# A change to a kernel

A Trainium2 kernel in Tile. Each change is traced through the code before it is run; then its result is given, and at the end why.

## The inputs

From the reference program:

~~~python
D_MODEL = 1024
BATCH = 1
SEQ = 1024
DEPTH = 2
CTX_LEN = 256
GRID_W = 64
D_MIX = D_MODEL
EPS = 1e-6
A_HEADS = 4
A_DK = 128
A_DV = 128
A_QK_WIDTH = A_HEADS * A_DK
A_WIDTH = A_HEADS * A_DV
A_CONV = 5
A_CHUNK = 64
B_HEADS = 4
B_NOPE = 64
B_ROPE = 32
B_V = 64
B_Q_LORA = 192
B_KV_LORA = 128
B_WIDTH = B_HEADS * B_V
B_QBLOCK = 128
ROPE_THETA = 10000.0
C_WIDTH = D_MIX - A_WIDTH - B_WIDTH
C_CONV = 3
IN_SIZES = (A_QK_WIDTH, A_QK_WIDTH, A_WIDTH, A_WIDTH, 2 * A_HEADS, 2 * A_HEADS,
            B_Q_LORA, B_KV_LORA + B_ROPE, B_WIDTH,
            C_WIDTH, C_WIDTH, C_WIDTH, C_WIDTH)
N_IN = sum(IN_SIZES)
kernel_name = "hybrid_parallel_heads_dit_block"
F32 = jnp.float32
_drawn_inputs = setup_inputs
def setup_inputs(seed: int = 0) -> dict:
    key = jax.random.key(seed)
    ks = jax.random.split(key, 20)
    nrm = lambda k, shape, s: jax.random.normal(k, shape, F32) * s
    x = nrm(ks[0], (BATCH, SEQ, D_MODEL), 1.0)
    c = nrm(ks[1], (BATCH, D_MODEL), 1.0)
    ctx = nrm(ks[2], (BATCH, CTX_LEN, D_MODEL), 1.0)
    c_ctx = nrm(ks[3], (D_MODEL,), 1.0)
    w_ada = nrm(ks[4], (DEPTH, D_MODEL, 3 * D_MODEL), 0.5 * D_MODEL ** -0.5)
    b_ada = nrm(ks[5], (DEPTH, 3 * D_MODEL), 0.02)
    norm_g = 1.0 + nrm(ks[6], (DEPTH, D_MODEL), 0.1)
    w_in = nrm(ks[7], (DEPTH, D_MODEL, N_IN), D_MODEL ** -0.5)
    gdn_conv = nrm(ks[8], (DEPTH, A_CONV, 2 * A_QK_WIDTH + A_WIDTH), A_CONV ** -0.5)
    gdn_a_log = jnp.log(jax.random.uniform(ks[9], (DEPTH, 2, A_HEADS), F32, 1.0, 16.0))
    dt = jnp.exp(jax.random.uniform(ks[10], (DEPTH, 2, A_HEADS), F32, math.log(1e-3), math.log(1e-1)))
    gdn_dt_bias = dt + jnp.log(-jnp.expm1(-dt))
    gdn_norm_g = 1.0 + nrm(ks[11], (DEPTH, A_DV), 0.1)
    mla_q_norm_g = 1.0 + nrm(ks[12], (DEPTH, B_Q_LORA), 0.1)
    mla_w_qb = nrm(ks[13], (DEPTH, B_Q_LORA, B_HEADS * (B_NOPE + B_ROPE)), B_Q_LORA ** -0.5)
    mla_kv_norm_g = 1.0 + nrm(ks[14], (DEPTH, B_KV_LORA), 0.1)
    mla_w_kvb = nrm(ks[15], (DEPTH, B_KV_LORA, B_HEADS * (B_NOPE + B_V)), B_KV_LORA ** -0.5)
    conv_w = nrm(ks[16], (DEPTH, C_CONV, C_WIDTH), C_CONV ** -0.5)
    w_out = nrm(ks[17], (DEPTH, D_MIX, D_MODEL), D_MIX ** -0.5)
    final_norm_g = 1.0 + nrm(ks[18], (D_MODEL,), 0.1)
    return {"x": x, "c": c, "ctx": ctx, "c_ctx": c_ctx, "w_ada": w_ada, "b_ada": b_ada,
            "norm_g": norm_g, "w_in": w_in, "gdn_conv": gdn_conv, "gdn_a_log": gdn_a_log,
            "gdn_dt_bias": gdn_dt_bias, "gdn_norm_g": gdn_norm_g, "mla_q_norm_g": mla_q_norm_g,
            "mla_w_qb": mla_w_qb, "mla_kv_norm_g": mla_kv_norm_g, "mla_w_kvb": mla_w_kvb,
            "conv_w": conv_w, "w_out": w_out, "final_norm_g": final_norm_g}
def setup_inputs(seed=0):
    import zlib
    import numpy as np
    out = dict(_drawn_inputs(seed))
    spreads = {}
    factors = {'ctx': 4.294,
     'c_ctx': 5.896,
     'gdn_norm_g': 2.864,
     'mla_q_norm_g': 8.0,
     'mla_w_qb': 4.418,
     'mla_kv_norm_g': 8.0}
    for name, (base, spread) in spreads.items():
        noise = np.random.default_rng([zlib.crc32(name.encode()), seed]).standard_normal(out[name].shape)
        drawn = base * np.exp(spread * noise) if base else spread * noise
        out[name] = __import__('jax').numpy.asarray(drawn.astype(out[name].dtype))
    for name, factor in factors.items():
        out[name] = (out[name] * factor).astype(out[name].dtype)
    return out
~~~

## The kernel

This version passes the check below. Parts that the changes do not touch are left out, as marked.

~~~python
from contextlib import ExitStack
import concourse.bass as bass
import concourse.tile as tile
from concourse import mybir
from concourse._compat import with_exitstack
F32 = mybir.dt.float32
F32R = mybir.dt.float32r
ACTF = mybir.ActivationFunctionType
ALU = mybir.AluOpType
AX = mybir.AxisListType
D = 1024
KD = 8
NT = 10
NX = 8
TOK = 1280
# ... lines 16 to 22 stand in the diff
@with_exitstack
def kernel_body(
    ctx: ExitStack,
    tc: tile.TileContext,
    x: bass.AP,
# ... lines 28 to 31 left out
    b_ada: bass.AP,
# ... lines 33 to 45 left out
    cst_in: bass.AP,
    out: bass.AP,
    dbg=None,
):
    nc = tc.nc
    DEPTH = w_ada.shape[0]
# ... lines 52 to 58 stand in the diff
        return sb.tile(shape, dtype, tag=name, name=name, bufs=1)
    def bank():
        return ps.tile([128, 512], F32, tag="b", name="bank", bufs=8)
    def dram(shape, name):
        return dr.tile(shape, F32, tag=name, name=name, bufs=1)
    def dump(name, ap):
        if dbg is not None and name in dbg:
            nc.sync.dma_start(out=dbg[name], in_=ap)
    V, A, P, T, S = nc.vector, nc.scalar, nc.gpsimd, nc.tensor, nc.sync
    def bc(ap, n):
        return ap.unsqueeze(2).to_broadcast([ap.shape[0], ap.shape[1], n])
    def split(raw, hi, lo):
        A.activation(out=hi, in_=raw, func=ACTF.Copy)
        V.tensor_tensor(out=lo, in0=raw, in1=hi.bitcast(F32), op=ALU.subtract)
    def copy_a(out, in_):
        A.activation(out=out, in_=in_, func=ACTF.Copy)
    def mm3(outp, pairs):
        n = len(pairs)
        for q, (lh, rh) in enumerate(pairs):
            T.matmul(outp, lhsT=lh, rhs=rh, start=q == 0, stop=q == n - 1)
    class Sched:
# ... lines 80 to 82 left out
        def add(self, *gens):
            for g in gens:
                self.lanes.append([self.now, g])
        def pool(self, gens, width):
            it = iter(gens)
            def worker():
                for g in it:
                    yield from g
            self.add(*[worker() for _ in range(width)])
        def tick(self, dt):
            self.now += dt
            for lane in list(self.lanes):
                if lane[0] <= self.now:
                    d = next(lane[1], self)
                    if d is self:
                        self.lanes.remove(lane)
                    else:
                        lane[0] = self.now + (3.0 if d is None else d)
        def until(self, cond):
            n = 0
            while not cond():
                self.tick(1.0)
                n += 1
                assert n < 3000
    sch = Sched()
    class Flags(dict):
        def put(self, key, delay=0.0):
# ... lines 110 to 126 stand in the diff
    cx_d = dram([2, 128, TOK], "cx_d")
    bx_d = dram([128, NT, 2, 128], "bx_d")
    mla_d = dram([NT, 128, 352], "mla_d")
    kt_d = dram([NT, 128, 4, 128], "kt_d")
# ... lines 131 to 136 left out
    xs_d = dram([NT, 128, D], "xs_d")
# ... lines 138 to 140 left out
    csl = const([128, KD, 32], "csl")
    gt = {nm: const([128, NT, 8], nm) for nm in ("beta", "gc", "negeg", "bco", "bd", "gtot")}
    beta, gc, negeg, bco, bd, gtot = (gt[k] for k in ("beta", "gc", "negeg", "bco", "bd", "gtot"))
    ab = const([128, NT, 16], "ab")
    ssk = const([128, 4, NT], "ssk")
    ssq = const([128, 4, NT], "ssq")
    rki = const([128, 4, NT], "rki")
    s_1 = const([128, 4, NT], "s_1")
# ... lines 149 to 158 stand in the diff
        S.dma_start(out=rows[68:74], in_=conv_w[l].rearrange("t (b p) -> (t b) p", p=128))
        S.dma_start(out=rows[74:75], in_=gdn_norm_g[l:l + 1])
# ... lines 161 to 172 stand in the diff
            self.pc = None
# ... lines 174 to 214 stand in the diff
                wa = st([128, 4, 256], "P4", name="wa")
# ... lines 216 to 227 stand in the diff
        return x[0, i * 128:(i + 1) * 128, :] if i < NX else ctx_in[0, (i - NX) * 128:(i - NX + 1) * 128, :]
    def alloc_h(g):
        n = GROUPS[g][1]
        if g < 2:
            return tuple(st([128, KD, n], "B16", F32R, name=f"h_{w}") for w in ("hi", "lo"))
        hc = st([128, 2, KD, n], "B16", F32R, name="h_c")
# ... lines 234 to 236 left out
    def load_x(l, i):
        xt = st([128, D], "T5", name="xt")
        S.dma_start(out=xt, in_=x_src(l, i))
        return xt
    def x_norm(xt, dst=None):
        s2 = st([128, 1], "st", name="s2")
        jk = st([128, D], "P4", name="jk")
        A.activation(out=jk, in_=xt, func=ACTF.Square, accum_out=s2)
        P.tensor_scalar(s2, s2, 1.0 / D, EPS, ALU.mult, ALU.add)
        P.tensor_tensor(s2, s2, nhalf[:, 0:1], ALU.pow)
        dst = jk if dst is None else dst
        V.tensor_scalar(dst, xt, s2, None, ALU.mult)
        return dst
    def h_tile(l, i, xn, h):
        y = LY[l]
        t = 1 if i >= NX else 0
        off = i * 128 - GROUPS[grp(i)][0]
        for q in range(2):
            pt = bank()
            for k in range(4):
                T.transpose(pt[:, k * 128:(k + 1) * 128], xn[:, (4 * q + k) * 128:(4 * q + k + 1) * 128], ident)
            hm = st([128, 4, 128], "P2", name="hm")
            for k in range(4):
                kk = 4 * q + k
                A.activation(out=hm[:, k], in_=pt[:, k * 128:(k + 1) * 128], func=ACTF.Identity,
                             scale=y["A2"][:, t, kk:kk + 1], bias=y["B2"][:, t, kk:kk + 1])
# ... lines 263 to 265 left out
            yield 1.0
    pc = bank()
    T.transpose(pc[:, 0:16], crow, ident[0:16, 0:16])
    A.activation(out=csl[:, :, 0:2].rearrange("p k t -> p t k"),
# ... lines 270 to 290 stand in the diff
        S.dma_start(out=wr, in_=w_in[l, :, c0:c0 + 128].rearrange("(k p) f -> p k f", p=128))
        return wr
    def split_w(wr):
        w = st([128, 2, KD, 128], "W8", F32R, name="w")
        split(wr, w[:, 0], w[:, 1])
        return w
    for l in range(DEPTH):
        last = l == DEPTH - 1
        n_act = NX if last else NT
        col = LY[l]["col"]
        S.dma_start(out=dtb[:, 0], in_=gdn_dt_bias[l].rearrange("a b -> (a b)").partition_broadcast(128))
        S.dma_start(out=dtb[:, 1], in_=gdn_a_log[l].rearrange("a b -> (a b)").partition_broadcast(128))
        wm, wmf = [], Flags()
        def load_mla():
            wm.extend(st([128, KD, N_AB], "B16", F32R, name=f"wm_{w}") for w in ("hi", "lo"))
            def get(k2):
                wr = st([128, 2, N_AB], "P4", name="wr")
                S.dma_start(out=wr, in_=w_in[l, 256 * k2:256 * k2 + 256, O_AB:O_AB + N_AB].rearrange("(k p) f -> p k f", p=128))
                return wr
            raws = [get(0), get(1)]
            for k2 in range(4):
                yield 2.0
                kk = slice(2 * k2, 2 * k2 + 2)
                split(raws.pop(0), wm[0][:, kk], wm[1][:, kk])
                if k2 < 2:
                    raws.append(get(k2 + 2))
            wmf.put(0)
# ... lines 318 to 328 left out
        def mla_tile(i):
            off = i * 128 - GROUPS[grp(i)][0]
            h_hi, h_lo = hg[grp(i)]
            pm = bank()
# ... lines 333 to 335 left out
            ml = st([128, 352], "P2", name="ml")
# ... lines 337 to 354 left out
        def gates_():
            A.activation(out=beta, in_=ab[:, :, 0:8], func=ACTF.Exp, scale=-1.0)
            V.tensor_scalar(beta, beta, 1.0, None, ALU.add)
            V.reciprocal(out=beta, in_=beta)
            av = st([128, NT, 8], "sm", name="av")
            e = st([128, NT, 8], "sm", name="e")
            V.tensor_tensor(out=av, in0=ab[:, :, 8:16], in1=dtb[:, 0:1].to_broadcast([128, NT, 8]), op=ALU.add)
            V.tensor_scalar(e, av, -1.0, None, ALU.mult)
            V.tensor_tensor(out=e, in0=e, in1=av, op=ALU.min)
            A.activation(out=e, in_=e, func=ACTF.Exp)
            eal = st([128, 8], "st", name="eal")
            A.activation(out=eal, in_=dtb[:, 1], func=ACTF.Exp)
            zz = st([128, NT, 8], "sm", name="zz")
            V.tensor_scalar(zz, e, 2.0, None, ALU.add)
            V.reciprocal(out=zz, in_=zz)
            V.tensor_tensor(out=zz, in0=zz, in1=e, op=ALU.mult)
            z2 = st([128, NT, 8], "sm", name="z2")
            V.tensor_tensor(out=z2, in0=zz, in1=zz, op=ALU.mult)
            V.tensor_scalar(e, z2, 2.0 / 17, 2.0 / 15, ALU.mult, ALU.add)
            for q in (13, 11, 9, 7, 5, 3, 1):
                V.tensor_tensor(out=e, in0=e, in1=z2, op=ALU.mult)
                V.tensor_scalar(e, e, 2.0 / q, None, ALU.add)
            V.tensor_tensor(out=e, in0=e, in1=zz, op=ALU.mult)
            V.scalar_tensor_tensor(out=e, in0=av, scalar=0.0, in1=e, op0=ALU.max, op1=ALU.add)
            V.scalar_tensor_tensor(out=e, in0=e, scalar=-1.0, in1=eal.unsqueeze(1).to_broadcast([128, NT, 8]),
                                   op0=ALU.mult, op1=ALU.mult)
            yield 12.0
            pg = bank()
            pg3 = pg[:, 0:160].rearrange("p (w i f) -> p w i f", w=2, i=NT)
            T.matmul(pg3[:, 0, :, 0:4], lhsT=cst[:, C_UP:C_UP + 128], rhs=e[:, :, 0:4], start=True, stop=True)
            T.matmul(pg3[:, 0, :, 4:8], lhsT=cst[:, C_LO:C_LO + 128], rhs=e[:, :, 4:8], start=True, stop=True)
            T.matmul(pg3[:, 1], lhsT=cst[:, C_ONE:C_ONE + 128], rhs=e, start=True, stop=True)
            V.tensor_copy(out=gc, in_=pg3[:, 0])
            A.activation(out=gtot, in_=pg3[:, 1], func=ACTF.Exp)
            V.tensor_tensor(out=bd, in0=pg3[:, 1], in1=gc, op=ALU.subtract)
            A.activation(out=bd, in_=bd, func=ACTF.Exp)
            eg = st([128, NT, 8], "sm", name="eg")
            A.activation(out=eg, in_=gc, func=ACTF.Exp)
            V.tensor_scalar(negeg, eg, -1.0, None, ALU.mult)
            yield
            to_rows(gc.rearrange("p a b -> p (a b)"), 0)
            to_rows(eg.rearrange("p a b -> p (a b)"), 1)
        def segs(n_tok):
            return [s for s in SEGS if s[0] < n_tok]
        def parts(n_tok):
            return [(g, t0, n, 2 + t0 if g < 2 else 1030) for g, (t0, n) in enumerate(GROUPS) if t0 < n_tok]
        class Block:
# ... lines 402 to 408 left out
            def mm(self, g):
                t0, n = GROUPS[g]
                pb = bank()
                for q, (wi, hi) in enumerate(((0, 0), (0, 1), (1, 0))):
                    for k in range(KD):
                        T.matmul(pb[:, 0:n], lhsT=self.w[:, wi, k, :], rhs=hg[g][hi][:, k, :], start=q + k == 0, stop=q == 2 and k == KD - 1)
                    sch.tick(0.0034 * n)
                self.ps[g] = pb
# ... lines 417 to 433 left out
        def conv_block(nm, h):
            n_tok = 1024 if (last and nm == "q") else TOK
# ... lines 436 to 459 left out
            def post1(b):
                sg = None
                if nm != "q":
                    sg = st([128, NT, 128], "T5", name="sg")
                ss = ssk if nm == "k" else ssq
                jk = st([128, 128], "h5", name="jk2") if nm != "v" else None
                for g, t0, n, _ in parts(n_tok):
                    pt = bank()
                    i0, m = t0 // 128, n // 128
                    for i in range(m):
                        T.transpose(pt[:, i * 128:(i + 1) * 128], src(i0 + i), ident)
                    p3 = pt[:, 0:n].rearrange("p (i d) -> p i d", i=m)
                    if nm == "v":
                        V.tensor_tensor(out=sg[:, i0:i0 + m], in0=p3, in1=bc(rki[:, h, i0:i0 + m], 128), op=ALU.mult)
                        continue
                    for i in range(m):
                        A.activation(out=jk, in_=pt[:, i * 128:(i + 1) * 128], func=ACTF.Square, accum_out=ss[:, h, i0 + i:i0 + i + 1])
                    if nm == "k":
                        V.tensor_copy(out=sg[:, i0:i0 + m], in_=p3)
                if nm == "k":
                    S.dma_start(out=kt_d[:, :, h, :].rearrange("i p d -> p i d"), in_=sg)
                    P.tensor_scalar(rki[:, h, :], ss[:, h, :], 1.0, EPS, ALU.mult, ALU.add)
                    P.tensor_tensor(rki[:, h, :], rki[:, h, :], half[:, 0:NT], ALU.pow)
                if nm == "v":
                    S.dma_start(out=vr_d[:, :, h, :].rearrange("i p d -> p i d"), in_=sg)
                if nm == "k" and h == 3:
                    r2 = st([128, 4, NT], "h5", name="r2")
                    V.tensor_scalar(r2, ssk, EPS, None, ALU.add)
                    V.reciprocal(out=r2, in_=r2)
                    for d in range(2):
                        V.tensor_tensor(out=bco[:, :, 4 * d:4 * d + 4], in0=beta[:, :, 4 * d:4 * d + 4],
                                        in1=r2.rearrange("p h i -> p i h"), op=ALU.mult)
                    V.tensor_tensor(out=bd, in0=bd, in1=bco, op=ALU.mult)
                    def bco_rows():
                        bt = st([128, 2, NT, 4], "h5", name="bt")
# ... lines 495 to 506 stand in the diff
        def z_block(base, j, dst):
            hold = {}
            def post_g(b, g):
                t0, n = GROUPS[g]
                if "z" not in hold:
                    hold["z"] = st([128, TOK], "T5", name="zs")
                A.activation(out=hold["z"][:, t0:t0 + n], in_=b.ps[g][:, 0:n], func=ACTF.Silu)
                if t0 + n == n_tok_a:
                    S.dma_start(out=dst[j, :, 0:n_tok_a], in_=hold["z"][:, 0:n_tok_a])
            def post0(b):
                for g, _, _, _ in parts(n_tok_a):
# ... lines 518 to 522 left out
        def c_block(j, part):
            hi = 1026 if last else 1286
            def post0(b):
                pr = parts(n_tok_a)
# ... lines 527 to 549 left out
        prepped, based, merged = Flags(), Flags(), Flags()
        def prep(i):
# ... lines 552 to 569 left out
            for bk in range(4):
                r = slice(32 * bk, 32 * bk + 32)
                P.tensor_copy(out=dg[r], in_=M[r, :, r])
            S.dma_start(out=mb_d[i].rearrange("h p c -> p h c"), in_=dg)
            prepped.put(i, 5.0)
        def prep_q(i):
            E = st([128, 4, 128], "P2", name="Eq")
            S.dma_start(out=E, in_=e_d[i])
            yield
            gcb = st([128, 8, 128], "P4", name="gcb")
            P.affine_select(out=gcb[:, 0:4], in_=E, pattern=[[0, 4], [1, 128]], base=0, channel_multiplier=-1,
                            compare_op=ALU.is_ge, fill=0.0)
            P.affine_select(out=gcb[:, 4:8], in_=E, pattern=[[0, 4], [-1, 128]], base=0, channel_multiplier=1,
                            compare_op=ALU.is_ge, fill=0.0)
            yield
            pq = bank()
            q3 = pq.rearrange("p (h f) -> p h f", h=4)
            for h in range(4):
                T.matmul(q3[:, h, :], lhsT=kq("k", h, i), rhs=kq("q", h, i), start=True, stop=True)
            for d in range(2):
# ... lines 590 to 596 stand in the diff
            bb = st([128, 32], "st", name="bb")
            for d in range(2):
                p0 = slice(64 * d, 64 * d + 64)
                S.dma_start(out=Mb[p0].rearrange("p a b -> p (a b)"),
                            in_=mb_d[i0:i0 + 4].rearrange("i h (b r) c -> (i h b) (r c)", b=4))
                S.dma_start(out=bb[p0], in_=row_d[2, 40 * d + 4 * i0:40 * d + 4 * i0 + 16, :].rearrange("q (b c) -> (q b) c", b=4))
            yield 4.0
            L = st([128, 32, 32], "T5", name="L")
            V.tensor_tensor(out=L[0:64], in0=Mb[0:64], in1=bc(bb[0:64], 32), op=ALU.mult)
            V.tensor_tensor(out=L[64:128], in0=Mb[64:128].rearrange("p a b -> p b a"),
                            in1=bb[64:128].unsqueeze(1).to_broadcast([64, 32, 32]), op=ALU.mult)
            N = Mb
            V.memset(N, 0.0)
            V.memset(N.rearrange("p a b -> p (a b)")[:, 0:1024:33], 1.0)
            yield
            for k in range(31, 0, -1):
                w = 32 - k
                pr = st([128, 256], "sm", name="pr")
# ... lines 615 to 622 stand in the diff
            based.put(bt, 4.0)
        def merge(i, bt, tl):
            while not based.ok(bt):
                yield 1.0
            M = st([128, 4, 128], "P2", name="Mm")
            S.dma_start(out=M, in_=mm_d[i])
            tt = st([128, 1152], "T5", name="tt")
# ... lines 630 to 632 left out
            N = st([128, 2, 4, 128], "P4", name="N")
            P.memset(N, 0.0)
# ... lines 635 to 637 left out
            for bk in range(4):
                r = slice(32 * bk, 32 * bk + 32)
                P.tensor_copy(out=N[r, :, :, r], in_=nd[r])
            V.transpose(tt[:, 256:512], tt[:, 0:256])
            P.memset(nt6, 0.0)
# ... lines 643 to 675 left out
            for h in range(4):
                for d in range(2):
                    a, e = 64 * d, 64 * (1 - d)
                    T.matmul(z23[e:e + 64, h, :], lhsT=M[a:a + 64, h, e:e + 64], rhs=nt6[a:a + 64, h, :],
                             start=True, stop=True, tile_position=(a, e))
            A.activation(out=Z2, in_=z23, func=ACTF.Copy, scale=-1.0)
            yield
            n23 = bank()[:, 0:256].rearrange("p (h c) -> p h c", h=4)
            for h in range(4):
                for d in range(2):
                    a, e = 64 * d, 64 * (1 - d)
                    T.matmul(n23[a:a + 64, h, :], lhsT=Z2[e:e + 64, h, :], rhs=N[e:e + 64, d, h, e:e + 64],
                             start=True, stop=True, tile_position=(e, a))
            for d in range(2):
                a, e = 64 * d, 64 * (1 - d)
                copy_a(N[a:a + 64, d, :, e:e + 64], n23[a:a + 64])
            S.dma_start(out=nn_d[i], in_=N)
            merged.put(i, 3.0)
        batches = ((6, 7, 8, 9), (0, 1, 2, 3), (4, 5))
        merges = [merge(i, bt, i - (6, 0, 2)[bt]) for bt in range(3) for i in batches[bt]]
        def run_blocks(blocks, hooks):
            n = len(blocks)
            for q in range(n):
# ... lines 699 to 706 stand in the diff
                    blocks[q + 3].load()
# ... lines 708 to 717 stand in the diff
            wq_r = st([128, 2, 384], "P4", name="wq_r")
            S.dma_start(out=wq_r[:, 0], in_=mla_w_qb[l, 0:128, :])
            S.dma_start(out=wq_r[0:64, 1], in_=mla_w_qb[l, 128:192, :])
            wk_r = st([128, 512], "P2", name="wk_r")
            for w in range(2):
                S.dma_start(out=wk_r[:, 256 * w:256 * w + 256].rearrange("p (h f) -> p h f", h=4),
                            in_=mla_w_kvb[l].rearrange("p (h s f) -> s p h f", h=4, s=2)[w])
            wq = st([128, 2, 2, 384], "W8", F32R, name="wq")
            for b_, m in ((0, 128), (1, 64)):
                V.tensor_scalar(wq_r[0:m, b_], wq_r[0:m, b_], col[0:m, 75 + b_:76 + b_], sc, ALU.mult, ALU.mult)
                split(wq_r[0:m, b_], wq[0:m, 0, b_], wq[0:m, 1, b_])
            wk = st([128, 2, 512], "P4", F32R, name="wk")
            V.tensor_scalar(wk_r, wk_r, col[:, 77:78], None, ALU.mult)
            split(wk_r, wk[:, 0], wk[:, 1])
            qkv.update(wq=wq, wk=wk)
            sch.add(q_tile(act[0]))
        kvf = Flags()
        def kv_lane(i):
            while len(merged) < NT:
# ... lines 737 to 747 left out
            cs = slice(i * 128, (i + 1) * 128)
# ... lines 749 to 751 left out
            kvf.put(i)
        act = [i for i in (8, 9, 0, 1, 2, 3, 4, 5, 6, 7) if i < n_act]
        Q = {}
        def q_tile(i):
            mq = st([128, 192], "P2", name="mq")
            S.dma_start(out=mq, in_=mla_d[i, :, 0:192])
            yield 3.0
            pt = bank()
            T.transpose(pt[:, 0:128], mq[:, 0:128], ident)
            T.transpose(pt[0:64, 128:256], mq[:, 128:192], ident)
            qa = st([128, 2, 2, 128], "P2", F32R, name="qa")
            for b_, m in ((0, 128), (1, 64)):
                src = pt[0:m, b_ * 128:b_ * 128 + 128]
                copy_a(qa[0:m, 0, b_], src)
                V.tensor_tensor(out=qa[0:m, 1, b_], in0=src, in1=qa[0:m, 0, b_].bitcast(F32), op=ALU.subtract)
            yield 2.0
            pq = bank()
            mm3(pq[:, 0:384], [(qa[0:m, a_, b_], qkv["wq"][0:m, w_, b_]) for b_, m in ((0, 128), (1, 64)) for a_, w_ in ((0, 0), (1, 0), (0, 1))])
            qs = st([128, 4, 96], "P2", name="qs")
# ... lines 771 to 777 stand in the diff
            qt = st([128, 2, 4, 128], "P4", F32R, name="qt")
            p3 = pt[0:96].rearrange("p (h f) -> p h f", h=4)
            copy_a(qt[0:96, 0], p3)
            V.tensor_tensor(out=qt[0:96, 1], in0=p3, in1=qt[0:96, 0].bitcast(F32), op=ALU.subtract)
            Q[i] = dict(qt=qt, sums=st([128, 4, 3], "st", name="sums"), P={}, PT={}, o={})
# ... lines 783 to 787 left out
        todo = [8, 9] * last + [i for i in range(NT) if i < NX or not last]
        def mla_next():
            i = todo.pop(0)
            mla_tile(i)
            sch.tick(3.7)
        def fill(cond):
            while not cond():
                if todo and wmf.ok(0) and hdone.ok(todo[0]):
                    mla_next()
# ... lines 797 to 802 stand in the diff
                yield 5.0
                x_norm(xt, xt)
                yield 2.0
                if grp(i) not in hg:
# ... lines 807 to 824 stand in the diff
                    pass
                hdone.put(i)
                if i == 0:
                    for _ in ml:
                        pass
                    for b in z2:
                        b.load()
# ... lines 832 to 837 stand in the diff
            for b, b.w in zip(z2, zpre):
                pass
            sch.add(load_mla())
        S.dma_start(out=dtb[:, 0], in_=gdn_dt_bias[l].rearrange("a b -> (a b)").partition_broadcast(128))
        S.dma_start(out=dtb[:, 1], in_=gdn_a_log[l].rearrange("a b -> (a b)").partition_broadcast(128))
        for b in z2:
            b.mm(0)
        fill(lambda: hdone.ok(4, 5, 6, 7))
# ... lines 846 to 849 left out
        if not last:
            for b in z2:
                b.mm(1)
                b.post_g(b, 1)
            fill(lambda: hdone.ok(8, 9))
        for q, b in enumerate(z2):
            g = parts(n_tok_a)[-1][0]
            b.mm(g)
            bl[q].split()
            b.post_g(b, g)
        bl[2].load()
# ... lines 861 to 867 stand in the diff
                    yield from prep_q(i)
                free.put("q")
            sch.add(lane())
        def start_prep():
            sch.pool([prep(i) for bt in batches for i in bt], 1)
        def start_base():
            def bases():
                for bt in range(3):
                    yield from base_inverse(bt, batches[bt])
            sch.add(bases())
        def start_merge():
            todo_m = list(merges)
            def worker(first):
                while todo_m:
                    if first or (len(based) == 3 and free.ok("ada", "q")):
                        yield from todo_m.pop(0)
# ... lines 884 to 897 stand in the diff
        kh = st([128, 4, 1024], "B16", F32R, name="kh")
        kl = st([128, 4, 1024], "B16", F32R, name="kl")
        kc = st([128, 2, 4, 256], "W8", F32R, name="kc")
        vx = st([128, NT, 256], "B16", name="vx")
        def v_tile(i):
            cs = slice(i * 128, (i + 1) * 128)
            pv = bank()
            wv = wk[:, :, 256:512]
            mm3(pv[:, 0:256], ((ckv[0][:, cs], wv[:, 0]), (ckv[1][:, cs], wv[:, 0]), (ckv[0][:, cs], wv[:, 1])))
            copy_a(vx[:, i], pv[:, 0:256])
        def k_pair(h0):
            ws = wk[:, :, 64 * h0:64 * h0 + 128]
            for g in (2, 0, 1):
                t0, n = GROUPS[g]
                cs = slice(t0, t0 + n)
                pk = bank()
                mm3(pk[:, 0:n], ((ws[:, 0], ckv[0][:, cs]), (ws[:, 0], ckv[1][:, cs]), (ws[:, 1], ckv[0][:, cs])))
# ... lines 915 to 956 left out
        def a_pv(i, pair):
# ... lines 958 to 968 left out
            if pair == 1:
                sm = st([128, 4], "st", name="smr")
# ... lines 971 to 997 left out
        def recur(d):
# ... lines 999 to 1013 left out
            for s, i in enumerate(order[d]):
                if nxt is None:
                    while not merged.ok(i):
# ... lines 1017 to 1024 left out
                if s:
                    p3 = bank().rearrange("p (h f) -> p h f", h=4)
                    for h in range(4):
                        T.matmul(p3[:, h], lhsT=kq("k", h, i), rhs=Sd[:, h], start=True, stop=True)
                    for h in range(4):
                        V.scalar_tensor_tensor(out=X[:, h], in0=p3[:, h], scalar=negeg[:, i, g0 + h:g0 + h + 1], in1=X[:, h],
                                               op0=ALU.mult, op1=ALU.add)
# ... lines 1032 to 1038 stand in the diff
                vd = st([128, 4, 128], "P2", name="vd")
                V.tensor_tensor(out=vd, in0=v3, in1=bc(bd[:, i, g0:g0 + 4], 128), op=ALU.mult)
                if need_o:
# ... lines 1042 to 1048 stand in the diff
                if need_o:
                    o3 = bank().rearrange("p (h f) -> p h f", h=4)
                    for h in range(4):
                        if s:
                            T.matmul(o3[:, h], lhsT=qd[:, h], rhs=Sd[:, h], start=True, stop=False)
                        T.matmul(o3[:, h], lhsT=ld["qk"][:, h], rhs=vv[:, h], start=not s, stop=True)
                if s:
                    for h in range(4):
                        V.scalar_tensor_tensor(out=Sd[:, h], in0=Sd[:, h], scalar=gtot[:, i, g0 + h:g0 + h + 1], in1=d3[:, h],
                                               op0=ALU.mult, op1=ALU.add)
                else:
                    V.tensor_copy(out=Sd, in_=d3)
                if need_o:
                    ot = st([128, 4, 128], "P2", name="ot")
                    if i in seen:
                        S.dma_start(out=ot, in_=o_d[i])
                        V.tensor_tensor(out=ot, in0=o3, in1=ot, op=ALU.add)
                    else:
                        copy_a(ot, o3)
# ... lines 1068 to 1084 left out
        gates = []
# ... lines 1086 to 1105 left out
        def finish(i):
# ... lines 1107 to 1120 left out
            P.tensor_tensor(so, so, nhalf[:, 0:4], ALU.pow)
            V.tensor_tensor(out=so, in0=so, in1=s_1[:, :, i], op=ALU.mult)
            V.tensor_tensor(out=ot, in0=ot, in1=bc(so, 128), op=ALU.mult)
            yield 3.0
            pt = bank()
            for h in range(4):
                T.transpose(pt[:, h * 128:(h + 1) * 128], ot[:, h], ident)
            V.scalar_tensor_tensor(out=raw[:, 0:4, :], in0=pt.rearrange("p (h f) -> p h f", h=4), scalar=col[:, 74:75], in1=za,
                                   op0=ALU.mult, op1=ALU.mult)
            mix = st([128, 2, KD, 128], "W8", F32R, name="mix")
            split(raw, mix[:, 0], mix[:, 1])
            xt = load_x(l, i)
            done[i] = xt
            yield 3.5
            for q in range(2):
                pw = bank()
                wh, wl = wo[q]
                mm3(pw, [(mix[:, a_, k], w_[:, k]) for a_, w_ in ((0, wh), (1, wh), (0, wl)) for k in range(KD)])
                cs = slice(512 * q, 512 * q + 512)
# ... lines 1140 to 1155 stand in the diff
        def ahead(q):
            for lag in (2, 1, 0):
                if 0 <= q - lag < n_act:
                    next(fg[q - lag], None)
        def h_lane(i, nl):
            xn = x_norm(done[i], done[i] if i in act[6:9] else None)
            yield 2.0
            while grp(i) == 1 and not wof.ok(1):
# ... lines 1164 to 1166 left out
            yield from h_tile(nl, i, xn, hg[grp(i)])
            hdone.put(i, 1.0)
        sch.add(load_wo())
# ... lines 1170 to 1249 left out
~~~

## The check

Each version is built for the chip and then run in the instruction-level simulator with its race detector on. The run must end, and the outputs must be finite and agree with the reference within bounds. A version can fail by a data race, a semaphore race, a deadlock, NaN or inf, wrong values, a read of memory that it has not written, or a refusal by the build. The simulator fills memory that was never written with NaN and refuses most reads of bytes that still belong to an earlier tile. Tile gives a tile its slot at its first write; tiles of one tag take their slots in the order in which the code first writes them, while other ready work may be reordered; a deadlock over slots is found when the kernel is built.

## Change 1, to the kernel above

~~~diff
--- before.py
+++ after.py
@@ -16,7 +16,7 @@
 EPS = 1e-6
 O_Q, O_K, O_V, O_ZA, O_AB, O_ZB, O_H, O_BG, O_CG, O_ZC = 0, 512, 1024, 1536, 2048, 2416, 2672, 2928, 3184, 3440
 N_AB = 368
-C_ID, C_UP, C_LO, C_ONE, C_COS, C_SIN, C_SEL, C_SUM, C_END = 0, 128, 256, 384, 512, 640, 768, 1024, 1056
+C_ID, C_SUM, C_UP, C_LO, C_ONE, C_COS, C_SIN, C_SEL, C_END = 0, 128, 160, 288, 416, 544, 672, 800, 1056
 GROUPS = ((0, 512), (512, 512), (1024, 256))
 SEGS = ((0, 2, 1024), (1024, 1030, 256))
 PADW = 1288
@@ -52,7 +52,7 @@
     sb = ctx.enter_context(tc.tile_pool(name="sb", bufs=1))
     ps = ctx.enter_context(tc.tile_pool(name="ps", bufs=1, space=bass.MemoryType.PSUM))
     dr = ctx.enter_context(tc.tile_pool(name="dr", bufs=1, space=bass.MemoryType.DRAM))
-    BUFS = {"B16": 7, "B4": 2, "W8": 2, "T5": 5, "P4": 4, "P2": 7, "sm": 4, "h5": 2, "st": 8}
+    BUFS = {"B16": 7, "B4": 2, "W8": 2, "T5": 5, "P4": 4, "P2": 7, "sm": 4, "h5": 2, "br": 1, "st": 8}
     def st(shape, tag, dtype=F32, name=None):
         return sb.tile(shape, dtype, tag=tag, name=name or tag, bufs=BUFS[tag])
     def const(shape, name, dtype=F32):
@@ -110,17 +110,17 @@
             self[key] = sch.now + delay
         def ok(self, *keys):
             return all(k in self and self[k] <= sch.now for k in keys)
-    crow = const([16, 128], "crow")
+    crow = st([16, 128], "sm", name="crow")
     S.dma_start(out=crow[0:8], in_=c[0].rearrange("(k p) -> k p", p=128))
     S.dma_start(out=crow[8:16], in_=c_ctx.rearrange("(k p) -> k p", p=128))
     cst = const([128, C_END], "cst")
-    S.dma_start(out=cst, in_=cst_in)
+    S.dma_start(out=cst[:, 0:C_UP], in_=cst_in[:, 0:C_UP])
     ident = cst[:, C_ID:C_ID + 128]
     cos = cst[:, C_COS:C_COS + 128].rearrange("p (t f) -> p t f", t=8)
     sin = cst[:, C_SIN:C_SIN + 128].rearrange("p (t f) -> p t f", t=8)
-    half = const([128, 40], "half")
+    half = const([128, NT], "half")
     P.memset(half, 0.5)
-    nhalf = const([128, 40], "nhalf")
+    nhalf = const([128, 4], "nhalf")
     P.memset(nhalf, -0.5)
     za_d = dram([4, 128, TOK], "za_d")
     zb_d = dram([2, 128, TOK], "zb_d")
@@ -149,10 +149,10 @@
     s_2 = const([128, 4, NT], "s_2")
     dtb = const([128, 2, 8], "dtb")
     P.memset(csl, 0.0)
-    LY = [dict(A2=const([128, 2, KD], f"A2{l}"), B2=const([128, 2, KD], f"B2{l}"), col=const([128, 78], f"col{l}"),
+    LY = [dict(A2=const([128, 2, KD], f"A2{l}"), B2=const([128, 2, KD], f"B2{l}"), col=const([128, 102], f"col{l}"),
                gate=dram([2, D], f"gate_d{l}")) for l in range(DEPTH)]
     def vectors(l):
-        rows = st([78, 128], "sm", name="rows")
+        rows = st([102, 128], "sm", name="rows")
         P.memset(rows, 0.0)
         S.dma_start(out=rows[0:60], in_=gdn_conv[l].rearrange("t (b p) -> (t b) p", p=128))
         S.dma_start(out=rows[60:68], in_=norm_g[l].rearrange("(k p) -> k p", p=128))
@@ -161,12 +161,12 @@
         S.dma_start(out=rows[75:76], in_=mla_q_norm_g[l:l + 1, 0:128])
         S.dma_start(out=rows[76:77, 0:64], in_=mla_q_norm_g[l:l + 1, 128:192])
         S.dma_start(out=rows[77:78], in_=mla_kv_norm_g[l:l + 1])
+        S.dma_start(out=rows[78:102], in_=b_ada[l].rearrange("(k p) -> k p", p=128))
         yield 4.0
         pc = bank()
-        T.transpose(pc[:, 0:78], rows, ident[0:78, 0:78])
-        copy_a(LY[l]["col"], pc[:, 0:78])
+        T.transpose(pc[:, 0:102], rows, ident[0:102, 0:102])
+        copy_a(LY[l]["col"], pc[:, 0:102])
     csum = cst[:, C_SUM:C_SUM + 32]
-    one_row = cst[0:1, C_ONE:C_ONE + 32]
     class Ada:
         def __init__(self, l, thirds):
             self.l, self.thirds, self.y = l, thirds, LY[l]
@@ -174,41 +174,35 @@
         def load(self, third, q, k4, wa):
             c0 = third * 1024 + 256 * q
             S.dma_start(out=wa, in_=w_ada[self.l, 512 * k4:512 * k4 + 512, c0:c0 + wa.shape[2]].rearrange("(k p) f -> p k f", p=128))
-        def mm(self, k4, wa):
-            if k4 == 0:
-                self.pm = bank()
+        def mm(self, k4, wa, pm):
             for r in range(4):
-                T.matmul(self.pm[32 * r:32 * r + 32, 0:256], lhsT=csl[:, 4 * k4 + r, :], rhs=wa[:, r, :],
+                T.matmul(pm[32 * r:32 * r + 32, 0:256], lhsT=csl[:, 4 * k4 + r, :], rhs=wa[:, r, :],
                          start=k4 == 0, stop=k4 == 1, tile_position=(0, 32 * r))
-        def close(self, third, q, brow=None):
-            c0 = third * 1024 + 256 * q
-            if brow is None:
-                brow = st([1, 256], "sm", name="brow")
-                S.dma_start(out=brow, in_=b_ada[self.l:self.l + 1, c0:c0 + 256])
+        def bias(self, q):
+            c0 = 2048 + 256 * q
+            brow = st([2, 256], "br", name="brow")
+            S.dma_start(out=brow, in_=b_ada[self.l, c0:c0 + 256].partition_broadcast(2))
+            return brow
+        def close(self, third, q, pm, brow=None):
             ms = st([128, 256], "sm", name="ms")
-            copy_a(ms, self.pm[:, 0:256])
-            yield 4.0
+            copy_a(ms, pm[:, 0:256])
+            yield 3.0
+            pc = bank()
             if third == 2:
-                pg = bank()
-                T.matmul(pg[0:32, 0:256], lhsT=one_row, rhs=brow, start=True, stop=False)
-                T.matmul(pg[0:32, 0:256], lhsT=csum, rhs=ms, start=False, stop=True)
-                gr = st([2, 256], "sm", name="gr")
-                copy_a(gr, pg[0:2, 0:256])
-                S.dma_start(out=self.y["gate"][:, 256 * q:256 * q + 256], in_=gr)
+                T.matmul(pc[0:32, 0:256], lhsT=csum, rhs=ms, start=True, stop=True)
+                V.tensor_tensor(out=brow, in0=pc[0:2, 0:256], in1=brow, op=ALU.add)
+                S.dma_start(out=self.y["gate"][:, 256 * q:256 * q + 256], in_=brow)
                 return
-            pc = bank()
             p3 = pc[:, 0:4].rearrange("p (b t) -> p b t", b=2)
             for b in range(2):
-                bs = slice(128 * b, 128 * b + 128)
-                T.matmul(p3[:, b], lhsT=brow[:, bs], rhs=one_row[:, 0:2], start=True, stop=False)
-                T.matmul(p3[:, b], lhsT=ms[:, bs], rhs=csum[:, 0:2], start=False, stop=True)
-            ks = slice(2 * q, 2 * q + 2)
-            if third == 0:
-                V.tensor_copy(out=self.y["B2"][:, :, ks], in_=p3.rearrange("p b t -> p t b"))
-            else:
-                for t in range(2):
-                    V.scalar_tensor_tensor(out=self.y["A2"][:, t, ks], in0=p3[:, :, t], scalar=1.0,
-                                           in1=self.y["col"][:, 60 + 2 * q:62 + 2 * q], op0=ALU.add, op1=ALU.mult)
+                T.matmul(p3[:, b], lhsT=ms[:, 128 * b:128 * b + 128], rhs=csum[:, 0:2], start=True, stop=True)
+            out = self.y["A2" if third else "B2"][:, :, 2 * q:2 * q + 2]
+            cols = self.y["col"]
+            def row(c0):
+                return cols[:, c0 + 2 * q:c0 + 2 * q + 2].unsqueeze(1).to_broadcast([128, 2, 2])
+            V.tensor_tensor(out=out, in0=p3.rearrange("p b t -> p t b"), in1=row(78 + 8 * third), op=ALU.add)
+            if third:
+                V.scalar_tensor_tensor(out=out, in0=out, scalar=1.0, in1=row(60), op0=ALU.add, op1=ALU.mult)
         def lane(self):
             todo = [(t, q, k4) for t in self.thirds for q in range(4) for k4 in range(2)]
             def get(n):
@@ -216,12 +210,15 @@
                 self.load(*todo[n], wa)
                 return wa
             for n, (t, q, k4) in enumerate(todo):
+                if k4 == 0:
+                    brow = self.bias(q) if t == 2 else None
+                    pm = bank()
                 wa = get(n)
-                yield 6.0
-                self.mm(k4, wa)
+                yield 6.5
+                self.mm(k4, wa, pm)
                 if k4 == 1:
-                    yield 1.0
-                    yield from self.close(t, q)
+                    yield 1.5
+                    yield from self.close(t, q, pm, brow)
     def x_src(l, i):
         if l:
             return xs_d[i]
@@ -270,21 +267,16 @@
                  in_=pc[:, 0:16].rearrange("p (t k) -> p t k", t=2), func=ACTF.Silu)
     ad = Ada(0, (0, 1))
     aws = [st([128, 4, 1024], "B16", name="wa0") for _ in range(4)]
-    x4 = []
     def aw(n):
-        t, k4, hf = n // 4, (n // 2) % 2, n % 2
+        t, hf, k4 = n // 4, (n // 2) % 2, n % 2
         ad.load(t, 2 * hf, k4, aws[2 * t + k4][:, :, 512 * hf:512 * hf + 512])
-    brows = st([1, 2048], "W8", name="brows")
-    S.dma_start(out=brows, in_=b_ada[0:1, 0:2048])
-    for n in range(5):
+    for n in range(4):
         aw(n)
     vec0 = vectors(0)
     next(vec0)
-    aw(5)
-    x4 += [load_x(0, 0), load_x(0, 1)]
-    aw(6)
-    x4 += [load_x(0, 2), load_x(0, 3)]
-    aw(7)
+    for n in range(4, 8):
+        aw(n)
+    S.dma_start(out=cst[:, C_UP:C_END], in_=cst_in[:, C_UP:C_END])
     hg, hdone = {}, Flags()
     def load_w(l, c0):
         wr = st([128, KD, 128], "P4", name="wr")
@@ -495,12 +487,12 @@
                         P.tensor_copy(out=bt, in_=bco.rearrange("p i (d h) -> p d i h", d=2))
                         yield 12.0
                         to_rows(bt.rearrange("p d i h -> p (d i h)"), 2)
+                        prepped.put("rows", 4.0)
                     sch.add(bco_rows())
                 if nm == "q" and h == 3:
                     m = n_tok // 128
                     V.tensor_scalar(s_2[:, :, 0:m], ssq[:, :, 0:m], 128.0, 128.0 * EPS, ALU.mult, ALU.add)
-                    nh = nhalf.rearrange("p (h i) -> p h i", h=4)
-                    P.tensor_tensor(s_1[:, :, 0:m], s_2[:, :, 0:m], nh[:, :, 0:m], ALU.pow)
+                    P.tensor_tensor(s_1[:, :, 0:m], s_2[:, :, 0:m], nhalf.unsqueeze(2).to_broadcast([128, 4, m]), ALU.pow)
                     V.reciprocal(out=s_2[:, :, 0:m], in_=s_2[:, :, 0:m])
             return Block(base * 128, n_tok, post0, post1)
         n_tok_a = n_act * 128
@@ -590,7 +582,7 @@
                 V.tensor_tensor(out=gcb[:, 4 * d:4 * d + 4], in0=q3, in1=gcb[:, 4 * d:4 * d + 4], op=ALU.mult)
             S.dma_start(out=qk_d[i].rearrange("p d h f -> p (d h) f"), in_=gcb)
         def base_inverse(bt, tiles):
-            while not prepped.ok(*tiles):
+            while not prepped.ok("rows", *tiles):
                 yield 1.0
             i0 = min(tiles[0], NT - 4) if len(tiles) == 4 else 2
             Mb = st([128, 32, 32], "T5", name="Mb")
@@ -615,8 +607,8 @@
                 pv = pr[:, 0:k * w].rearrange("p (a b) -> p a b", a=k)
                 V.tensor_tensor(out=pv, in0=bc(L[:, 0:k, k], w), in1=N[:, k:k + 1, k:32].to_broadcast([128, k, w]), op=ALU.mult)
                 V.tensor_tensor(out=N[:, 0:k, k:32], in0=N[:, 0:k, k:32], in1=pv, op=ALU.subtract)
-                if k % 5 == 1:
-                    yield 4.0
+                if k % 3 == 1:
+                    yield 2.8
             V.tensor_copy(out=L[0:64], in_=N[0:64])
             V.tensor_copy(out=L[64:128], in_=N[64:128].rearrange("p a b -> p b a"))
             S.dma_start(out=blk_o[bt].rearrange("d i h (b r) c -> (d i h b) (r c)", b=4), in_=L.rearrange("p a b -> p (a b)"))
@@ -699,8 +691,10 @@
                 if q in hooks:
                     hooks[q]()
                 b = blocks[q]
-                for g, _, w, _ in parts(b.n_tok):
+                for n_g, (g, _, w, _) in enumerate(parts(b.n_tok)):
                     b.mm(g)
+                    if n_g == 0 and q > 1 and blocks[q - 2].post1:
+                        blocks[q - 2].post1(blocks[q - 2])
                 if q + 2 < n:
                     blocks[q + 2].split()
                 if q + 3 < n:
@@ -708,10 +702,6 @@
                 if q == n - 2:
                     load_qkv()
                 b.post0(b)
-                if q and blocks[q - 1].post1:
-                    blocks[q - 1].post1(blocks[q - 1])
-            if blocks[-1].post1:
-                blocks[-1].post1(blocks[-1])
         qkv = {}
         sc = 96.0 ** -0.5
         def load_qkv():
@@ -771,7 +761,7 @@
             copy_a(qs.rearrange("p h f -> p (h f)"), pq[:, 0:384])
             if i < NX:
                 rope(qs[:, :, 64:96], i, 4)
-            yield 4.0
+            yield 6.0
             pt = bank()
             for h in range(4):
                 T.transpose(pt[0:96, h * 128:(h + 1) * 128], qs[:, h, :], ident)
@@ -797,6 +787,12 @@
                 else:
                     sch.tick(1.0)
                     assert sch.now < 1e4, (l, todo, hdone, wmf)
+        free = Flags()
+        def adas():
+            yield from Ada(l, (2,)).lane()
+            if not last:
+                yield from Ada(l + 1, (0, 1)).lane()
+            free.put("ada")
         if l == 0:
             def x_lane(i):
                 xt = load_x(0, i)
@@ -807,18 +803,30 @@
                     hg[grp(i)] = alloc_h(grp(i))
                 yield from h_tile(0, i, xt, hg[grp(i)])
                 hdone.put(i, 1.0)
-            for n, (t, q) in enumerate((t, q) for t in (0, 1) for q in range(4)):
-                if n == 4:
-                    next(vec0, None)
-                if n in (4, 6):
-                    for xt in x4[n - 4:n - 2]:
-                        x_norm(xt, xt)
-                for k4 in range(2):
-                    ad.mm(k4, aws[2 * t + k4][:, :, 256 * q:256 * q + 256])
-                for _ in ad.close(t, q, brows[:, 1024 * t + 256 * q:1024 * t + 256 * q + 256]):
-                    pass
+            x4 = [load_x(0, 0), load_x(0, 1)]
             ml = load_mla()
             next(ml)
+            x4 += [load_x(0, 2), load_x(0, 3)]
+            ends = []
+            for t in (0, 1):
+                for hf in range(2):
+                    pms = [bank(), bank()]
+                    for k4 in range(2):
+                        for j in range(2):
+                            q = 2 * hf + j
+                            ad.mm(k4, aws[2 * t + k4][:, :, 256 * q:256 * q + 256], pms[j])
+                        if k4 == 0:
+                            for e in ends:
+                                next(e, None)
+                    ends = [ad.close(t, 2 * hf + j, pms[j]) for j in range(2)]
+                    for e in ends:
+                        next(e)
+                    if t + hf == 0:
+                        next(vec0, None)
+            for e in ends:
+                next(e, None)
+            for xt in x4:
+                x_norm(xt, xt)
             hg[0] = alloc_h(0)
             for i in range(4):
                 for _ in h_tile(0, i, x4[i], hg[0]):
@@ -832,6 +840,7 @@
                         b.split()
                 if i == 2:
                     sch.pool([x_lane(j) for j in range(4, NT)], 2)
+                    sch.add(adas())
                 if i:
                     mla_next()
         else:
@@ -861,7 +870,6 @@
         if not last:
             sch.add(vectors(l + 1))
         fill(lambda: not todo)
-        free = Flags()
         def start_prep_q():
             def lane():
                 for i in range(n_act):
@@ -884,14 +892,11 @@
                     else:
                         yield 1.0
             sch.add(worker(True), worker(False))
-        def adas():
-            yield from Ada(l, (2,)).lane()
-            if not last:
-                yield from Ada(l + 1, (0, 1)).lane()
-            free.put("ada")
         def start_kv():
             sch.pool([kv_lane(i) for i in range(NT)], 3)
-        sch.add(gates_(), adas())
+        sch.add(gates_())
+        if last:
+            sch.add(adas())
         run_blocks(bl, {4: start_prep, 5: start_base, 9: start_prep_q, 8: start_merge, 21: start_kv})
         sch.until(lambda: len(kvf) == NT)
         wk, ckv, pes = qkv["wk"], qkv["c"], qkv["pe"]
@@ -1032,7 +1037,7 @@
                     if need_o:
                         qsrc = KQ["q"][0][:, :, i * 128:(i + 1) * 128] if i < NX else KQ["q"][1][:, :, (i - NX) * 128:(i - NX + 1) * 128]
                         P.tensor_tensor(qd, qd, qsrc, ALU.mult)
-                    yield 2.0
+                    yield 2.8
                 v3 = bank().rearrange("p (h f) -> p h f", h=4)
                 for h in range(4):
                     T.matmul(v3[:, h], lhsT=ld["n"][:, h], rhs=X[:, h], start=True, stop=True)
@@ -1042,7 +1047,7 @@
                     vv = ld["vr"]
                     for h in range(4):
                         A.activation(out=vv[:, h], in_=v3[:, h], func=ACTF.Copy, scale=bco[:, i, g0 + h:g0 + h + 1])
-                yield 1.8
+                yield 2.6
                 d3 = bank().rearrange("p (h f) -> p h f", h=4)
                 for h in range(4):
                     T.matmul(d3[:, h], lhsT=ld["kt"][:, h], rhs=vd[:, h], start=True, stop=True)
@@ -1140,16 +1145,19 @@
                 tm = st([128, 512], "P2", name="tm")
                 V.tensor_tensor(out=tm, in0=pw, in1=gates[0 if i < NX else 1][:, cs], op=ALU.mult)
                 V.tensor_tensor(out=xt[:, cs], in0=xt[:, cs], in1=tm, op=ALU.add)
+                if last:
+                    if q == 0:
+                        sf = st([128, 2], "st", name="sf")
+                    A.activation(out=tm, in_=xt[:, cs], func=ACTF.Square, scale=D ** -0.5, accum_out=sf[:, q:q + 1])
             if not last:
                 S.dma_start(out=xs_d[i], in_=xt)
-            else:
-                sf = st([128, 1], "st", name="sf")
-                tm = st([128, D], "P4", name="tm")
-                A.activation(out=tm, in_=xt, func=ACTF.Square, accum_out=sf)
-                P.tensor_scalar(sf, sf, 1.0 / D, EPS, ALU.mult, ALU.add)
-                P.tensor_tensor(sf, sf, nhalf[:, 0:1], ALU.pow)
-                V.scalar_tensor_tensor(out=xt, in0=xt, scalar=sf, in1=gates[1], op0=ALU.mult, op1=ALU.mult)
-                S.dma_start(out=out[0, i * 128:(i + 1) * 128, :], in_=xt)
+                return
+            V.scalar_tensor_tensor(out=sf[:, 0:1], in0=sf[:, 0:1], scalar=EPS, in1=sf[:, 1:2], op0=ALU.add, op1=ALU.add)
+            P.tensor_tensor(sf[:, 0:1], sf[:, 0:1], nhalf[:, 0:1], ALU.pow)
+            for q in range(2):
+                cs = slice(512 * q, 512 * q + 512)
+                V.scalar_tensor_tensor(out=xt[:, cs], in0=xt[:, cs], scalar=sf[:, 0:1], in1=gates[1][:, cs], op0=ALU.mult, op1=ALU.mult)
+                S.dma_start(out=out[0, i * 128:(i + 1) * 128, cs], in_=xt[:, cs])
         done, hdone, zpre = {}, Flags(), []
         fg = [finish(i) for i in act]
         hg.clear()
~~~

### Trace

**Step 1, hunks in order.**
- Offsets: `C_SUM` moves to 128, the rest shift, and `C_END` stays 1056.
- `BUFS` gains `"br": 1`.
- `crow` moves to tag `sm`; `cst` loads in two DMAs; `half` becomes [128, 10] and `nhalf` [128, 4].
- `col` grows to 102 columns, `rows` to 102 partitions; `one_row` is removed.
- `Ada`: the bank `pm` is passed in, `bias` is new, `close` is rewritten, `lane` changes.
- Preamble: `aw` indices change, `brows` goes, the `x4` loads move.
- `bco_rows` puts `"rows"`, and `base_inverse` waits for it with other yields.
- `run_blocks` calls `post1` two blocks back, and the tail calls go.
- `adas` and `free` move up; in layer 0 `adas` starts at `i == 2`.
- `q_tile` and `recur` yields grow; `finish` norms by halves.

**Step 2, constants.** The widths are 128, 32, 128, 128, 128, 128, 128, 256, so ends fall at 128, 160, 288, 416, 544, 672, 800, 1056. The first DMA covers 0 to 160, which holds `ident` and `csum`. The preamble before `S.dma_start(out=cst[:, C_UP:C_END], ...)` reads only `ident`; `C_UP`, `C_COS` and others are read in later code, after that write. How the host fills `cst_in` is not printed, nor is any further use of `one_row`.

**Step 3, rows and columns.** `b_ada[l]` has 3072 values, giving 24 rows of 128: partitions 78 to 101. The transpose uses `ident[0:102, 0:102]`. `row(78 + 8 * third)` gives columns 78 + 2q for third 0 and 86 + 2q for third 1; q = 3 ends at 85 and 93. `row(60)` is `norm_g`. Each matches a 128-wide block of its 256-wide q.

**Step 4, `close` arithmetic and legality.** Before: A2 = (sum + bias + 1) · g. Now `out = p3 + bias`, then `(out + 1) * row(60)`: the same. One operand is PSUM, the other SBUF, on the Vector engine. The two `p3[:, b]` matmuls both start in one bank on disjoint columns; the Trainium skill's PSUM page says a start clears bits, not data, and each group is a single matmul, so nothing is lost. For third 2, `pc[0:2]` plus `brow` [2, 256] goes to `gate` [2, 256], shapes equal, both from partition 0.

**Step 5, preamble by hand.** `aw`: n = 0 gives (t, hf, k4) = (0,0,0), n = 1 (0,0,1), n = 2 (0,1,0), n = 7 (1,1,1). All eight halves of `aws` are written; `ad.mm` reads columns 256q with q = 2hf + j, inside half hf. First trip: `pms[0]`, `pms[1]` take k4 = 0, then k4 = 1, then two `ms` copies, then `next(vec0, None)` writes `col`. The pending `ends` finish in trip two, at k4 = 0, after `col` is written. The last pair finishes in `for e in ends: next(e, None)`, before `h_tile` reads A2 and B2. Banks live: two `pms` and one or two `pc`, of eight. The interleaved groups of `pms[0]` and of `pms[1]` are in separate banks.

**Step 6, tag `sm` in the preamble.** `crow` is dead after its transpose. `rows`, `ms`, `ms` follow: at most three live of four.

**Step 7, does early `adas` read layer 1's `col` before `vectors(1)` writes it?** Third 2 takes 4 × (6.5 + 6.5 + 1.5 + 3) = 70 units before layer 1's first chunk, whose close comes about 16 later. From `i == 2` to `sch.add(vectors(l + 1))` lie two `mla_next` (7.4), z matmuls (10.4 + 10.4 + 5.2) and fills. Five more MLA tiles at 3.7, even if all run before, bring this to about 52, with 4.0 more before the write. So `col` is written about 30 units ahead, and coarse ticks only delay the lane.

**Step 8, can early `adas` starve a tag at `gates_`?** The first stretch of `gates_` keeps `av`, `e`, `zz`, `z2` live, all four `sm` slots. A `ms` held across `yield 3.0` would be a fifth; formerly `gates_` ran before `adas` had any `ms`. If it coincides, `z2`'s first write on the Vector engine waits for the TensorE matmul that reads `ms`. That matmul needs `ms`, `csum` and a bank. Before it on that queue stand block 0's matmuls, whose weights were split earlier, and their banks were freed by work earlier in the code. None needs `z2`. It is a wait, not a cycle.

**Step 9, `P4` and `br`.** The lane keeps one `wa` live at a time. In layer 0 `load_mla` is exhausted at `i == 0`, and the z loads are split at once. `bl` loads are left out there; two of them plus `wa` plus a transient `jk` make four. `br`: `bias` for q + 1 is written after q's gate DMA in code, so its slot frees.

**Step 10, `run_blocks`.** Old order: post0(q), post1(q−1), mm(q+1). New: post0(q), first mm(q+1), post1(q−1). The same work shifts by one group, before post0(q+1), so block tiles live no further past another post0. During it one `ps` bank is held. The dropped tail is post1 of blocks n−2 and n−1; hook 21 shows n ≥ 22, while the twelve conv blocks with printed `post1` fit well before. The list `bl` is left out, so which blocks end it is not shown.

**Step 11, row 2 of `row_d`.** `base_inverse` reads it after `prepped.ok("rows", ...)`, put after `to_rows`. The later `post1` therefore cannot place the read ahead of the write in code.

**Step 12, `nhalf` and `half`.** Printed reads are `half[:, 0:NT]`, `nhalf[:, 0:1]`, `nhalf[:, 0:4]` and a broadcast of 4 to [128, 4, m]: all in range.

**Step 13, `finish`.** Square with scale D^-0.5 gives x²/D; each half accumulates into its own `sf` column. (sf0 + EPS) + sf1, then power −0.5: the old value. `tm` is overwritten after its read by the add, an order Tile tracks. Both columns are written before use. Non-last layers return after the `xs_d` store, as nothing followed.

**Step 14, space.** `br` adds 1024 B and `col` 192; `crow` frees 512 and the halves 224: +480 B. `B4`'s width is not printed, so the total cannot be formed.

**Step 15, weighing.** The longer yields in `q_tile` and `recur` hold `P2` tiles a little longer; no printed line shows a cycle. The riskiest new access is `row(78 + 8 * third)` in layer 1's early lane, closed by 70 units of gate work ahead of it. What remains are unseen lines: the host table, the tail of `bl`, and slot pressure. A pass is forecast.

Verdict before the run: it passes the check (chance of passing: 77 in 100).

### Result

The version passed the check.

## Why change 1 passed

A near version read memory that it had not written, or went out of bounds:

~~~text
RuntimeError: Attempt to read data for sbuf tensor col0_105 (id: 26) accessed memory that's uninitialized
~~~

From that version to this one (the hunks that bear on the fault; 3 others are left out):

~~~diff
--- before.py
+++ after.py
@@ -186,7 +184,7 @@
             S.dma_start(out=brow, in_=b_ada[self.l, c0:c0 + 256].partition_broadcast(2))
             return brow
-        def close(self, third, q, brow=None):
+        def close(self, third, q, pm, brow=None):
             ms = st([128, 256], "sm", name="ms")
-            copy_a(ms, self.pm[:, 0:256])
+            copy_a(ms, pm[:, 0:256])
             yield 3.0
             pc = bank()
@@ -809,11 +808,22 @@
             next(ml)
             x4 += [load_x(0, 2), load_x(0, 3)]
-            for n, (t, q) in enumerate((t, q) for t in (0, 1) for q in range(4)):
-                if n == 1:
-                    next(vec0, None)
-                for k4 in range(2):
-                    ad.mm(k4, aws[2 * t + k4][:, :, 256 * q:256 * q + 256])
-                for _ in ad.close(t, q):
-                    pass
+            ends = []
+            for t in (0, 1):
+                for hf in range(2):
+                    pms = [bank(), bank()]
+                    for k4 in range(2):
+                        for j in range(2):
+                            q = 2 * hf + j
+                            ad.mm(k4, aws[2 * t + k4][:, :, 256 * q:256 * q + 256], pms[j])
+                        if k4 == 0:
+                            for e in ends:
+                                next(e, None)
+                    ends = [ad.close(t, 2 * hf + j, pms[j]) for j in range(2)]
+                    for e in ends:
+                        next(e)
+                    if t + hf == 0:
+                        next(vec0, None)
+            for e in ends:
+                next(e, None)
             for xt in x4:
                 x_norm(xt, xt)
~~~

In the new `close`, third 0 too reads `col`: `row(78 + 8 * third)` is an operand of the B2 add. So layer 0's `col` must be written, by resuming `vec0`, before any `close` goes past `yield 3.0`. This is the weakest place.

The near version drained each `close` at once with `for _ in ad.close(t, q): pass`, and resumed `vec0` only `if n == 1`. At n = 0, q = 0 it therefore read columns 78 and 79 of `col0` before `copy_a(LY[l]["col"], pc[:, 0:102])` was issued. The message names the tensor, `col0_105`, but not the reader; the add at n = 0 is the likely one, being the first reader in code order.

Here `next(e)` runs each `close` only to `yield 3.0`, that is, through the `ms` copy. `if t + hf == 0: next(vec0, None)` then writes `col`, and the pending `ends` resume in the next trip at `k4 == 0`. Passing `pm` explicitly lets two closes be open without sharing `self.pm`.

The old kernel resumed `vec0` at n = 4, and that sufficed: its third 0 took the bias from `brows`, and only third 1 read `col`. The rule, that a read must follow the write in code, comes from the code; the refusal of unwritten bytes comes from the message.

On a chip. No chip run of this version is shown, and a pass in the simulator leaves that open.

The trace in hindsight. Step 5 decided it: it puts `next(vec0, None)` before the pending `ends` finish, which is the order that the near version lacked. Step 15 instead ranks layer 1's early lane as riskiest.

Step 7's "Five more MLA tiles" fits the printed lines. `todo` holds ten and `if i: mla_next()` runs three, but tiles 8 and 9 become ready together, and that ends the last printed `fill` before `sch.add(vectors(l + 1))`. So only tiles 3 to 7 can run before it: 7.4 + 26.0 + 18.5 = 51.9. Inexact in step 7 is "about 16 later"; the read comes after 6.5 + 6.5 + 1.5 + 3 = 17.5. The margin is 87.5 − 55.9 = 31.6, less the few idle ticks of `fill`, so "about 30 units" stands.

Steps 8, 9 and 10 rested on left-out lines. The pass settles their slot doubts at the build, and the tail of `bl` and the layout of `cst_in` in the simulator.

To carry over. When a value moves from its own tile into a shared one that a generator fills, list every new reader, the first loop trip included, and check that the generator is resumed past its write before that reader's code runs.
